# A change to a kernel

A Trainium2 kernel in raw Bass. Each change is traced through the code before it is run; then its result is given, and at the end why.

## The inputs

From the reference program:

~~~python
D_MODEL = 2048
BATCH = 1
SEQ = 256
DEPTH = 1
HEAD_DIM = 64
A_Q_HEADS = 12
A_KV_HEADS = 4
A_GROUP = A_Q_HEADS // A_KV_HEADS
WINDOW = 128
BLOCK = 128
B_HEADS = 12
C_HEADS = 4
C_HEAD_DIM = 128
MEM_TOKENS = 256
N_BRANCHES = 3
A_WIDTH = A_Q_HEADS * HEAD_DIM
A_KV_WIDTH = A_KV_HEADS * HEAD_DIM
B_WIDTH = B_HEADS * HEAD_DIM
C_WIDTH = C_HEADS * C_HEAD_DIM
EPS = 1e-6
NEG = -1e30
IN_SIZES = (A_WIDTH, A_KV_WIDTH, A_KV_WIDTH, A_WIDTH,
            B_WIDTH, B_WIDTH, B_WIDTH, B_WIDTH, B_HEADS,
            C_WIDTH, C_WIDTH,
            N_BRANCHES * D_MODEL)
IN_WIDTH = sum(IN_SIZES)
IN_OFFSETS = tuple(int(o) for o in np.cumsum(IN_SIZES)[:-1])
N_MEM = 256
CONV_WIDTH = D_MODEL // 2
CONV_K = 3
HG_HEADS = 8
HG_KEY_DIM = 128
HG_VAL_DIM = D_MODEL // 2 // HG_HEADS
HG_FWIDTH = HG_HEADS * HG_KEY_DIM
HG_VWIDTH = HG_HEADS * HG_VAL_DIM
HG_CHUNK = 64
LOG_TINY = 1e-30
MEM_HEADS = 4
MEM_HEAD_DIM = D_MODEL // 2 // MEM_HEADS
BRANCH_WIDTH = D_MODEL // 2
def setup_inputs(seed=0):
    out = dict(first_inputs(seed))
    for name, value in second_inputs(seed + 1).items():
        if name != "x":
            out[name + "_2"] = value
    return out
def setup_inputs(seed=0):
    import zlib
    import numpy as np
    out = dict(_drawn_inputs(seed))
    spreads = {}
    factors = {'norm_gain': 6.48,
     'mem_norm_gain': 8.0,
     'q_gain_a': 8.0,
     'k_gain_a': 8.0,
     'sinks_a': 54.904,
     'q_gain_b': 8.0,
     'k_gain_b': 8.0,
     'q_gain_c': 8.0,
     'k_gain_c': 8.0,
     'hg_norm_w_2': 200.0,
     'norm_mix_post_2': 104.276,
     'norm_mem_2': 200.0,
     'norm_ffn_pre_2': 77.742,
     'norm_ffn_post_2': 165.503,
     'conv_ffn_b_2': 200.0,
     'conv_mix_w_2': 4.508,
     'norm_mix_pre_2': 8.0,
     'mem_2': 2.878,
     'w_mem_kv_2': 2.872}
    for name, (base, spread) in spreads.items():
        noise = np.random.default_rng([zlib.crc32(name.encode()), seed]).standard_normal(out[name].shape)
        drawn = base * np.exp(spread * noise) if base else spread * noise
        out[name] = __import__('jax').numpy.asarray(drawn.astype(out[name].dtype))
    for name, factor in factors.items():
        out[name] = (out[name] * factor).astype(out[name].dtype)
    return out
~~~

## The kernel

This version passes the check below. Parts that the changes do not touch are left out, as marked.

~~~python
from contextlib import ExitStack
import numpy as np
import concourse.bass as bass
from concourse import mybir
F32 = mybir.dt.float32
F32R = mybir.dt.float32r
U8 = mybir.dt.uint8
ALU = mybir.AluOpType
ACT = mybir.ActivationFunctionType
AX = mybir.AxisListType.X
P = 128
D = 2048
S = 256
T = S // P
KT = D // P
NB = 512
EPS = 1e-6
# ... lines 18 to 20 left out
HD = 64
AH, AKV, AG = 12, 4, 3
BH = 12
CH, CD = 4, 128
AW, AKW, BW, CW = AH * HD, AKV * HD, BH * HD, CH * CD
# ... lines 26 to 30 left out
BR = D // 2
HH, HK = 8, 128
MH, MD = 4, 256
FF = 5632
FT = FF // P
HQ_AT, MQ_AT, G2_AT = 3 * BR, 7 * BR, 8 * BR
LOG_TINY = float(np.log(np.float32(1e-30)))
LEVELS = [1, 2, 4, 8, 16, 32, 64]
V_NORM, V_MEM, V_MIX, V_MEM2, V_FFN = (0, 0), (0, 16), (0, 32), (0, 48), (0, 64)
V_CONV, V_HG = (0, 80), (0, 104)
# ... lines 41 to 46 left out
def shape_constants():
# ... lines 48 to 51 left out
    before = own + P
# ... lines 53 to 64 left out
class Stage:
    def __init__(self, sem, name, **steps):
        self.steps = steps
        self.sems = {e: sem(f"{name}_{e}") for e in steps}
        self.place = {e: 0 for e in steps}
    def after(self, engine, step, it=0):
        n = self.steps[engine]
        return self.sems[engine], it * len(n) + n.index(step) + 1
    def mark(self, engine, step):
        n = self.steps[engine]
        assert n[self.place[engine]] == step, (n[self.place[engine]], step)
        self.place[engine] = (self.place[engine] + 1) % len(n)
        return self.sems[engine], 1
class Phase:
    def __init__(self, name, times, sizes, before):
        self.name, self.times, self.sizes, self.n = name, times, sizes, len(sizes)
# ... lines 81 to 88 left out
def plan():
# ... lines 90 to 102 left out
    phases, before = {}, None
    for name, times, sizes, blocks in spec:
        before = Phase(name, times, sizes, before)
        before.blocks = blocks
# ... lines 107 to 114 left out
):
# ... lines 116 to 121 left out
    def at(name, offset, shape, dt=F32):
        assert name not in names
        names.add(name)
        return nc.alloc_sbuf_tensor_at(name, [P, *shape], dt, offset=base + offset)
    CHUNK = 2 * NB * 4
    TK = S * 4
# ... lines 128 to 130 left out
    O_AT = CONST_AT + 11776
    W_AT = O_AT + 48 * TK
# ... lines 133 to 137 left out
    oh = at("oh", O_AT, [24, S], F32R)
    ol = at("ol", O_AT + 24 * TK, [24, S], F32R)
# ... lines 140 to 144 left out
    def const(name, shape, dt=F32):
        size = int(np.prod(shape)) * (1 if dt == U8 else 4)
        t = at(name, cursor[0], shape, dt)
        cursor[0] += (size + 31) // 32 * 32
        assert cursor[0] <= O_AT
        return t
# ... lines 151 to 166 left out
    mm = const("mm", [4])
    es = const("es", [8])
    den = const("den", [8])
    rden = const("rden", [8])
# ... lines 171 to 177 stand in the diff
    pc = at("pc", W_AT + 40960, [T, 2 * CW])
    mk1 = at("mk1", W_AT + 49152, [T, 2 * CW])
    x_in = at("x_in", W_AT + 16384, [T, D])
    mem_in = [at("mem_in0", O_AT + 16 * TK, [D]), at("mem_in1", O_AT + 40 * TK, [D])]
# ... lines 182 to 217 left out
    hg = at("hg", W_AT, [4, T, BR])
# ... lines 219 to 225 left out
    d_qt = at("d_qt", O_AT + 22 * TK, [2, S])
    d_kt = at("d_kt", O_AT + 40 * TK, [2, S])
    d_p = at("d_p", O_AT + 42 * TK, [T, S])
    d_pt = at("d_pt", O_AT + 44 * TK, [T, S])
# ... lines 230 to 247 stand in the diff
    gpost = at("gpost", W_AT + 32768, [D])
    F_W = W_AT + 40960
    f_g = at("f_g", F_W, [T, NB])
# ... lines 251 to 257 left out
    tp = [ctx.enter_context(nc.psum_tensor(f"tp{n}", [P, NB], F32)) for n in range(2)]
    sc = [ctx.enter_context(nc.psum_tensor(f"sc{n}", [P, NB], F32)) for n in range(2)]
# ... lines 260 to 274 left out
        return dict(pe=[f"t{n}" for n in range(banks)], act=[f"h{n}" for n in range(banks)],
                    dve=[f"l{n}" for n in range(banks)])
    def norm_stage(name):
        s = split_steps(BANKS)
        return Stage(sem, name, pe=s["pe"], act=[f"sq{n}" for n in range(4 * T)] + ["rt"] + s["act"], dve=["ms", "e", "r", "n0", "n1"] + s["dve"])
# ... lines 280 to 282 left out
    x_norm, x2_norm = (Stage(sem, n, act=[f"sq{k}" for k in range(4 * T)] + ["rt"], dve=["ms", "e", "r"])
                       for n in ("x_norm", "x2_norm"))
# ... lines 285 to 301 left out
    ub_split = Stage(sem, "ub_split", **split_steps(3))
    me_prep = Stage(sem, "me_prep", act=["sq0", "sq1", "rt", "silu"], dve=["ms0", "ms1", "e", "r"])
    me = Stage(sem, "me", pe=["qk", "s", "pt", "o"], act=["q", "k", "p", "pt"], dve=["qn", "kn", "m", "rd", "on", "u"])
    uc_split = Stage(sem, "uc_split", **split_steps(2))
    y1_split = Stage(sem, "y1_split", **split_steps(BANKS))
    y2_split = Stage(sem, "y2_split", **split_steps(BANKS))
    sig_free = sem("sig_free")
    GATES = ("gate_a", "gate_b", "gate_c", "gate_conv", "gate_mem", "gate_hg")
    out1 = Stage(sem, "out1", dve=[f"x{n}" for n in range(4)])
# ... lines 311 to 319 stand in the diff
        if n < len(LEVELS):
            hr_dve += [f"suf{n}", f"pre{n}"]
        if n > 0:
# ... lines 323 to 330 stand in the diff
    ffs = Stage(sem, "ffs", pe=["g0", "g1", "v0", "v1"], act=["ev", "gelu", "h"],
                dve=[f"{k}" for c in range(4) for k in (f"c{c}", f"b{c}1", f"b{c}2")] + ["y", "l"])
    post2 = Stage(sem, "post2", act=["rt"], dve=[f"w{q}" for q in range(4)] + ["ms", "e", "r"] + [f"x{q}" for q in range(4)])
# ... lines 334 to 368 left out
    def positions(ph):
# ... lines 370 to 375 left out
            res.append([block, k, size, False])
            k += size
# ... lines 378 to 383 stand in the diff
        own = lambda k: k
        if name in ("a_proj", "b_proj", "conv_proj", "mq_proj", "hg_proj", "ffn_first", "ffn_up"):
# ... lines 386 to 388 left out
        if name.startswith("gate"):
            if block == 0:
                return xh, xl, own
            first = {"gate_a": 16, "gate_b": 0, "gate_c": 6, "gate_conv": 0, "gate_mem": 16, "gate_hg": 8}[name]
            return oh, ol, lambda k: first + k
        if name == "out":
            return oh, ol, lambda k: OUT_SLOTS[k]
        if name == "out_2":
            return oh, ol, lambda k: OUT2_SLOTS[k]
        if name == "mem_kv_2":
# ... lines 399 to 423 stand in the diff
        engine.drain().then_inc(phase_end, 1)
        if wait:
            engine.wait_ge(*ended(name))
# ... lines 427 to 429 left out
    def _(sp):
        def rows(dst, vec, n, landed=in_const):
            sp.dma_start(dst, vec.rearrange("(r c) -> r c", c=P) if n > 1 else vec).then_inc(landed, 16)
# ... lines 433 to 455 left out
        def load(ph, i, n=1):
# ... lines 457 to 467 left out
        ph = phases["a_proj"]
# ... lines 469 to 511 left out
    def _(pe):
        def mm(o, lhsT, rhs, start=True, stop=True):
            return nc.tensor.matmul(o, lhsT, rhs, start=start, stop=stop)
        def tr(o, in_):
            k = in_.shape[0]
            return nc.tensor.transpose(o, in_, ident[0:k, :])
        def chunk(ph, i, j, pos):
            blk, k0, size, last = pos
# ... lines 520 to 525 left out
            for kk in range(size):
                ks = place(k0 + kk)
                for t in range(T):
                    tok = slice(t * P, (t + 1) * P)
                    o = acc[pair][t][:]
                    end = last and kk == size - 1
# ... lines 532 to 535 left out
        def stream(side, ready=None):
            def body(ph, i):
                for j, pos in enumerate(positions(ph)):
                    if ready:
                        ready(i, j)
                    chunk(ph, i, j, pos)
                    side(i, j)
            return body
        nothing = lambda i, j: None
        def split(st, src, ready, n, kts=None):
            bank = tp[n % 2]
            if n >= 2:
                pe.wait_ge(*st.after("dve", f"l{n - 2}"))
            if ready:
                pe.wait_ge(*ready)
            for kk in range(2):
                for t in range(T):
                    ins = tr(bank[:, kk * S + t * P:kk * S + (t + 1) * P], src(t, (2 * n + kk) * P))
            ins.then_inc(*st.mark("pe", f"t{n}"))
# ... lines 555 to 649 left out
        def forget(i, j):
# ... lines 651 to 675 left out
            if 6 <= j < 9:
                g = j - 6
                pe.wait_ge(*fg.after("act", "p", i))
                if g >= 2:
                    pe.wait_ge(*fg.after("act", f"pt{g - 2}", i))
# ... lines 681 to 691 stand in the diff
                    pe.wait_ge(*st.after("dve", f"l{len(at_) - 1}"))
            return stream(both, have)
        pe.wait_ge(*ua_split.after("dve", "l2"))
        run(pe, "gate_a", stream(late(forget)))
        end_phase(pe, "gate_a", wait=False)
# ... lines 697 to 727 left out
        run(pe, "gate_b", stream(late(memory)),
            first=for_branch(ub_split, lambda t, c: pb[:, t, 3 * BW + c:3 * BW + c + P], fg.after("dve", "u", D // NB - 1),
                             [0, 0, 4], memory_first))
        end_phase(pe, "gate_b", wait=False)
        run(pe, "gate_c", stream(nothing),
            first=for_branch(uc_split, lambda t, c: pc[:, t, CW + c:CW + c + P], me.after("dve", "u", D // NB - 1), [0, 1], nothing))
# ... lines 734 to 748 left out
        def hg_side(i, j):
# ... lines 750 to 772 left out
            if j == 10:
# ... lines 774 to 777 left out
                ins.then_inc(*ma.mark("pe", "pt"))
            if j == 12:
                pe.wait_ge(*ma.after("act", "pt", i))
                for t in range(T):
                    for m in range(T):
# ... lines 783 to 805 stand in the diff
                    ins.then_inc(*hr.mark("pe", "d"))
                if 1 <= j < 8:
# ... lines 808 to 815 left out
                if j == 8:
                    pe.wait_ge(*hr.after("dve", "gr7", it))
                    pe.wait_ge(*hr.after("dve", "mk5", it))
                    mm(sc[0][:, 0:P], h_g[:, 0:P], h_g[:, P:S]).then_inc(*hr.mark("pe", "s7"))
                if j == 9:
                    pe.wait_ge(*hr.after("act", "off", it))
                    pe.wait_ge(*hr.after("dve", "mk6", it))
                    v = lambda t: hg[:, 2, t, bass.ds(it * HK, HK)]
                    mm(sc[1][:, 0:HK], h_sc[:, 0], v(0))
                    mm(sc[1][:, HK:2 * HK], h_off[:], v(0), stop=False)
                    mm(sc[1][:, HK:2 * HK], h_sc[:, 1], v(1), start=False).then_inc(*hr.mark("pe", "o"))
# ... lines 827 to 837 stand in the diff
        def ffn(i, at_, step):
            st, n = ("g", f_g) if step < 2 else ("v", f_v)
            h = step % 2
            pe.wait_ge(*ffs.after("act", "ev", i))
            if step >= 2:
                pe.wait_ge(*ffs.after("dve", f"b{2 * h + 1}2", i))
            for c in range(2):
                for t in range(T):
                    ins = tr(tp[h][:, c * S + t * P:c * S + (t + 1) * P], n[:, t, (2 * h + c) * P:(2 * h + c + 1) * P])
            ins.then_inc(*ffs.mark("pe", f"{st}{h}"))
# ... lines 848 to 855 stand in the diff
            ffn(FT // 4 - 1, 0, step)
        end_phase(pe, "ffn_up", wait=False)
        run(pe, "ffn_down", stream(nothing))
    @block_ctx.scalar
    def _(act):
        def go(o, in_, func=ACT.Copy, **kw):
            return nc.scalar.activation(o, in_, func, **kw)
# ... lines 863 to 867 left out
        def stream(side, skip_last=False):
            def body(ph, i):
                for j in range(ph.n):
                    c = ph.chunk(i, j + LEAD)
                    if not (skip_last and j + LEAD >= ph.n):
                        slot = (ph.c0 + j + LEAD) % RING
                        size = ph.sizes[j + LEAD] if j + LEAD < ph.n else 2
# ... lines 875 to 885 stand in the diff
            return p[0] if p[3] else None
        def split_hi(st, dst, n, gain=None):
            act.wait_ge(*st.after("pe", f"t{n}"))
            for kk in range(2):
                k = 2 * n + kk
                kw = dict(func=ACT.Identity, scale=vcol[:, gain[0], gain[1] + k:gain[1] + k + 1]) if gain else {}
# ... lines 892 to 908 left out
        def stepwise(st, dst, gain=None):
# ... lines 910 to 915 left out
        def norm_stats(st, src, bank):
            for n in range(4 * T):
                square(st, src, bank, n)
            act.wait_ge(*st.after("dve", "e"))
            go(rn[:], rn[:], ACT.Sqrt).then_inc(*st.mark("act", "rt"))
# ... lines 921 to 936 stand in the diff
                both(i, j)
# ... lines 938 to 944 stand in the diff
            convert(c, c, 2, 1)
        def a_side(i, j):
# ... lines 947 to 950 left out
        go_phase("a_proj", a_side, lambda t, i, b: pa[:, t, bass.ds(i * 2 * NB + b * NB, NB)],
                 before=scales(x_norm, lambda t: x_in[:, t], sc[1], rnx), scale=lambda b: rnx)
# ... lines 953 to 980 left out
        go_phase("b_proj", late(window), lambda t, i, b: pb[:, t, bass.ds(i * 2 * NB + b * NB, NB)], scale=lambda b: rnx,
                 peel_first=True)
# ... lines 983 to 1010 left out
        def for_branch(st, dst, at_, side, gain=None):
            def both(i, j):
                if isinstance(i, int) and i == 0 and j in at_:
                    for n in (n for n, k in enumerate(at_) if k == j):
                        split_hi(st, dst, n, gain)
                if side:
                    side(i, j)
            return both
        def gate_side(name, more=None):
# ... lines 1020 to 1033 stand in the diff
                for what, dst, bank in (("q", b_qt, tp[0]), ("k", b_kt, tp[1])):
                    act.wait_ge(*fg.after("pe", what, i))
                    kw = lambda w: dict(func=ACT.Identity, scale=gqk[0:w, 1:2]) if what == "q" else {}
                    go(dst[:, 0], bank[:, 0:S], **kw(P))
                    go(dst[0:HD, 1], bank[0:HD, S:2 * S], **kw(HD)).then_inc(*fg.mark("act", what))
# ... lines 1039 to 1054 left out
        for n, src in enumerate((pc, mk1)):
# ... lines 1056 to 1099 left out
        def hg_side(i, j):
            if j == -1:
                go(cb_st[:], cv[:, 0, :, bass.ds(i * 2 * P, 2 * P)]).then_inc(*conv.mark("act", "cb"))
            if j == 4:
                act.wait_ge(*conv.after("dve", "y", i))
                for n in range(2):
                    ins = go(oh[:, bass.ds(i * 2 + n, 1)].rearrange("p a b -> p (a b)"), v_tm[:, n])
                ins.then_inc(*conv.mark("act", "h"))
                go(d_q[:], mq[:, :, bass.ds(i * MD, MD)], ACT.Copy, scale=MD ** -0.5).then_inc(*ma.mark("act", "sq"))
                go(d_k[:], mk2[:, :, bass.ds(i * MD, MD)]).then_inc(*ma.mark("act", "sk"))
            if j == 5:
                for what, dst, bank in (("q", d_qt, tp[0]), ("k", d_kt, tp[1])):
                    act.wait_ge(*ma.after("pe", what, i))
                    go(dst[:].rearrange("p a b -> p (a b)"), bank[:]).then_inc(*ma.mark("act", what))
            if j == 8:
                act.wait_ge(*ma.after("dve", "m", i))
                for t in range(T):
                    ins = go(d_p[:, t], sc[0][:, t * S:(t + 1) * S], ACT.Exp, bias=nmax[:, t:t + 1], accum_out=den[:, t:t + 1])
                ins.then_inc(*ma.mark("act", "p"))
            if j == 10:
# ... lines 1120 to 1150 stand in the diff
                if j < 8:
                    n = j
# ... lines 1153 to 1159 stand in the diff
                    go(e[1], pre[1], ACT.Exp).then_inc(*hr.mark("act", f"er{n}"))
                if j == 8:
                    act.wait_ge(*hr.after("pe", "s7", it))
                    go(h_off[:], sc[0][:, 0:P]).then_inc(*hr.mark("act", "off"))
# ... lines 1164 to 1184 stand in the diff
            def side(i, j):
                ph = ph_of[0]
                blk = ends(ph, j)
# ... lines 1188 to 1190 left out
                if i or blk:
                    last = (i, blk - 1) if blk else (i - 1, ph.blocks - 1)
# ... lines 1193 to 1206 left out
        def ffn_ev(i, blk, ph):
            act.wait_ge(chunk_done, ph.chunk(i, KT // 2 * (blk + 1) - 1) + 1)
            for t in range(T):
                go((f_g, f_v)[blk][:, t], acc[blk][t][:], ACT.Identity, scale=rnf[:, t:t + 1]).then_inc(acc_free[blk], 1)
        def ffn_up(first, ph):
            def side(i, j):
                if not first:
                    x2_scales(i, j)
# ... lines 1215 to 1221 stand in the diff
                if j == 15:
                    ffn_ev(i, 1, ph)
                    act.drain().then_inc(*ffs.mark("act", "ev"))
# ... lines 1225 to 1239 left out
        ph_of[0] = ph = phases["ffn_down"]
        k = keep(ffe, ff)
        stream(k)(ph, 0)
        stream(k, skip_last=True)(ph, 1)
# ... lines 1244 to 1246 left out
    def _(dve):
# ... lines 1248 to 1252 left out
        def stream(side, skip_last=False):
            def body(ph, i):
                for j in range(ph.n):
                    if not (skip_last and j + LEAD >= ph.n):
                        size = ph.sizes[j + LEAD] if j + LEAD < ph.n else 2
                        convert(ph.chunk(i, j + LEAD), (ph.c0 + j + LEAD) % RING, size)
                    side(i, j)
            return body
        nothing = lambda i, j: None
        def split_lo(st, dst, hi_of, n, gain=None):
            dve.wait_ge(*st.after("act", f"h{n}"))
            for kk in range(2):
                k = 2 * n + kk
                src, h = tp[n % 2][:, kk * S:(kk + 1) * S], hi_of(k).bitcast(F32)
# ... lines 1267 to 1284 left out
        def over(ap, shape):
            return ap.unsqueeze(len(ap.shape)).to_broadcast(shape)
# ... lines 1287 to 1297 left out
        def stepwise(st, dst, hi_of, gain=None):
# ... lines 1299 to 1410 left out
        def for_branch(st, dst, hi_of, at_, side, gain=None):
            def both(i, j):
                if isinstance(i, int) and i == 0 and j in at_:
                    for n in (n for n, k in enumerate(at_) if k == j):
                        split_lo(st, dst, hi_of, n, gain)
                if side:
                    side(i, j)
            return both
        def gate_side(ph, y, first, more=None):
            def side(i, j):
                if more:
                    more(i, j)
                if j != ph.n - 1:
                    return
                dve.wait_ge(acc_free[0], 2 * ph.use(i, 0) + T)
                dve.wait_ge(chunk_done, ph.chunk(i, j) + 1)
                for t in range(T):
                    v.tensor_tensor(sig[:, t], sig[:, t], acc[1][t][:], ALU.mult).then_inc(acc_free[1], 1)
                for t in range(T):
                    dve.wait_ge(acc_free[1], 2 * ph.use(i, 1) + t + 1)
                    col = y[:, t, bass.ds(i * NB, NB)]
                    if first:
                        v.tensor_copy(col, sig[:, t]).then_inc(sig_free, 1)
                    else:
                        v.tensor_tensor(col, col, sig[:, t], ALU.add).then_inc(sig_free, 1)
            return side
        def forget(i, j):
            if j == -1:
                for what, dst, col, h0 in (("qn", b_qn, 0, 0), ("kn", b_kn, BW, BH)):
                    src = pb[:, :, bass.ds(i * AG * HD + col, AG * HD)].rearrange("p t (h d) -> p t h d", d=HD)
# ... lines 1441 to 1501 left out
        body = stream(gate_side(phases["gate_b"], y1, False, for_branch(
# ... lines 1503 to 1505 left out
        body = stream(gate_side(phases["gate_c"], y1, False, for_branch(
# ... lines 1507 to 1510 left out
        def out_side(i, j):
# ... lines 1512 to 1517 left out
            blk, _, _, last = positions(ph)[j]
# ... lines 1519 to 1538 left out
        def hg_side(i, j):
# ... lines 1540 to 1562 left out
            if j == 7:
                dve.wait_ge(*ma.after("pe", "s", i))
                v.tensor_reduce(nmax[:, 0:T], sc[0][:].rearrange("p (t m) -> p t m", t=T), AX, ALU.max, negate=True).then_inc(*ma.mark("dve", "m"))
            if j == 9:
                dve.wait_ge(*ma.after("act", "p", i))
                v.reciprocal(rden[:, 0:T], den[:, 0:T]).then_inc(*ma.mark("dve", "rd"))
            if j == 12:
                dve.wait_ge(*ma.after("pe", "o", i))
# ... lines 1571 to 1603 stand in the diff
                q = qt[:, bass.ds(it, 1)].rearrange("p a b -> p (a b)")
                if j == 0:
# ... lines 1606 to 1608 left out
                if j < 8:
# ... lines 1610 to 1617 left out
                    v.tensor_tensor(g[0], e[0], halves(h_k[:], s)[0], ALU.mult).then_inc(*hr.mark("dve", f"gl{n}"))
                    dve.wait_ge(*hr.after("act", f"er{n}", it))
                    v.tensor_tensor(g[1], e[1], halves(q, s)[1], ALU.mult).then_inc(*hr.mark("dve", f"gr{n}"))
                    if n < len(LEVELS):
                        shape = [P, S // (2 * s), s]
                        v.tensor_tensor(suf[0], suf[0], pre[1][:, :, s - 1:s].to_broadcast(shape), ALU.add).then_inc(*hr.mark("dve", f"suf{n}"))
                        dve.wait_ge(*hr.after("dve", f"suf{n}", it))
                        v.tensor_tensor(pre[1], pre[1], pre[0][:, :, s - 1:s].to_broadcast(shape), ALU.add).then_inc(*hr.mark("dve", f"pre{n}"))
# ... lines 1626 to 1656 stand in the diff
        def gain_block(st, kept, src, gain, b):
            dve.wait_ge(*kept.after("act", f"m{b}{T - 1}"))
            part = src[:, :, b * NB:(b + 1) * NB]
            v.tensor_tensor(part, part, gain[:, b * NB:(b + 1) * NB].unsqueeze(1).to_broadcast([P, T, NB]), ALU.mult).then_inc(*st.mark("dve", f"w{b}"))
        def post(st, ph, src, res):
            dve.wait_ge(acc_free[1], 2 * ph.use(ph.times - 1, ph.blocks - 1) + T)
            v.tensor_reduce(rn[:], ss4[:], AX, ALU.add).then_inc(*st.mark("dve", "ms"))
# ... lines 1664 to 1703 left out
        def ffn_lo(i):
            dve.wait_ge(*ffs.after("act", "h", i))
            k = bass.ds(i * 4, 4)
            v.tensor_tensor(fl[:, k], f_a[:], fh[:, k].bitcast(F32), ALU.subtract).then_inc(*ffs.mark("dve", "l"))
# ... lines 1708 to 1716 stand in the diff
        run(dve, "ffn_up", stream(ffn_side))
        last = FT // 4 - 1
# ... lines 1719 to 1723 left out
        ph = phases["ffn_down"]
# ... lines 1725 to 1729 left out
        stream(down_side, skip_last=True)(ph, 1)
# ... lines 1731 to 1749 left out
~~~

## The check

Each version is built for the chip and then run in the instruction-level simulator with its race detector on. The run must end, and the outputs must be finite and agree with the reference within bounds. A version can fail by a data race, a semaphore race, a deadlock, NaN or inf, wrong values, a read of memory that it has not written, or a refusal by the build. The simulator fills memory that was never written with NaN and refuses most reads of bytes that still belong to an earlier tile.

## Change 1, to the kernel above

~~~diff
--- before.py
+++ after.py
@@ -171,7 +171,7 @@
     cq = const("cq", [T, BH])
     logf = const("logf", [T, BH])
     tf = const("tf", [T, BH])
-    ssk = const("ssk", [8])
+    h_ss = const("h_ss", [HH, T])
     ident = kc[:, K_ID:K_ID + P]
     pa = at("pa", W_AT, [T, A_COLS])
     pb = at("pb", W_AT + 16384, [T, 4 * BW])
@@ -230,18 +230,12 @@
     qt = at("qt", W_AT + 32768, [HH, S])
     zt = at("zt", W_AT + 40960, [HH, S])
     H_AT, H2_AT = O_AT + 8 * TK, O_AT + 32 * TK
-    h_a = at("h_a", H_AT, [S])
-    h_l = at("h_l", H_AT + 1024, [S])
-    h_pre = at("h_pre", H_AT + 2048, [S])
-    h_suf = at("h_suf", H_AT + 3072, [S])
-    h_k = at("h_k", H_AT + 4096, [S])
-    h_e = at("h_e", H_AT + 5120, [S])
-    h_g = at("h_g", H_AT + 6144, [S])
-    h_sc = at("h_sc", H2_AT, [T, P])
-    h_off = at("h_off", H2_AT + 1024, [P])
-    h_o = at("h_o", H2_AT + 1536, [T, HK])
-    h_ls = at("h_ls", H2_AT + 2560, [S])
-    h_d = at("h_d", H2_AT + 3584, [S])
+    h_l, h_pre, h_suf, h_k, h_ls, h_d, h_kz, h_e = (
+        at(n, H_AT + TK * k, [S]) for k, n in enumerate(("h_l", "h_pre", "h_suf", "h_k", "h_ls", "h_d", "h_kz", "h_e")))
+    h_g = at("h_g", H2_AT, [S])
+    h_sc = at("h_sc", H2_AT + TK, [T, P])
+    h_off = at("h_off", H2_AT + 2 * TK, [P])
+    h_sq = at("h_sq", H2_AT + 3 * TK, [T, HK])
     y2 = at("y2", W_AT, [T, D])
     mix = at("mix", W_AT, [T, D])
     x2 = at("x2", W_AT + 16384, [T, D])
@@ -311,9 +305,10 @@
     conv = Stage(sem, "conv", pe=["u", "b"], act=["cb", "h"], dve=["u", "c0", "c1", "c2", "y", "l"])
     ma = Stage(sem, "ma", pe=["q", "k", "s", "pt", "o"], act=["sq", "sk", "q", "k", "p", "pt"], dve=["m", "rd", "u"])
     ym_split = Stage(sem, "ym_split", **split_steps(4))
-    hg_prep = Stage(sem, "hg_prep", pe=[f"t{n}" for n in range(8)], act=[f"t{n}" for n in range(8)] + ["silu"])
+    hg_prep = Stage(sem, "hg_prep", pe=[f"t{n}" for n in range(8)], act=[f"t{n}" for n in range(8)])
     LV = range(len(LEVELS))
-    hp = Stage(sem, "hp", act=["e1", "l1", "e2", "l2", "k"], dve=["a", "ls", "d0", "d", "lf", "lf0", "kz", "k"])
+    hp1 = Stage(sem, "hp1", act=["e1", "l1"], dve=["a"])
+    hp2 = Stage(sem, "hp2", act=["e2", "k", "l2"], dve=["ls", "d0", "d", "kz", "lf", "lf0", "k"])
     hr_dve = ["dg"]
     for n in range(len(LEVELS) + 1):
         hr_dve += [f"gl{n}", f"gr{n}"]
@@ -323,8 +318,9 @@
             hr_dve += [f"mk{n - 1}"]
     hr = Stage(
         sem, "hr", pe=["d"] + [f"s{n}" for n in LV] + ["s7", "o"],
-        act=[f"e{k}{n}" for n in range(8) for k in "lr"] + ["off", "sq0", "sq1", "rt"],
-        dve=hr_dve + ["e", "r", "on", "u"])
+        act=[f"e{k}{n}" for n in range(8) for k in "lr"] + ["off", "sq0", "sq1"],
+        dve=hr_dve + ["u"])
+    hn = Stage(sem, "hn", act=["rt"], dve=["e", "r"] + [f"n{n}" for n in range(4)])
     yb_split = Stage(sem, "yb_split", **split_steps(4))
     mixs, ffe = (Stage(sem, n, act=[f"m{b}{t}" for b in range(4) for t in range(T)]) for n in ("mixs", "ffe"))
     post1 = Stage(sem, "post1", act=["rt"], dve=[f"w{q}" for q in range(4)] + ["ms", "e", "r"] + [f"x{q}" for q in range(4)])
@@ -378,6 +374,7 @@
         for j, r in enumerate(res):
             r[3] = j + 1 == len(res) or res[j + 1][0] != r[0]
         return res
+    HEAD_PAIRS = {1: [0], 2: [1], 3: [2], 4: [3], 5: [4, 5], 6: [6, 7]}
     OUT_SLOTS = [*range(10, 24), 0, 1]
     OUT2_SLOTS = [*range(0, 8), *range(16, 24)]
     def stationary(name, block):
@@ -399,25 +396,26 @@
             return m2h, m2l, own
         return fh, fl, own
     block_ctx = ctx.enter_context(nc.Block())
-    def run(engine, name, body, first=None, last=None):
+    def run(engine, name, body, first=None, last=None, lasts=1):
         ph = phases[name]
         begin, end = 0, ph.times
         if first or ph.c0 == 0:
             (first or body)(ph, 0)
             begin = 1
         if last:
-            end -= 1
+            end -= lasts
         if end - begin == 1:
             body(ph, begin)
         elif end > begin:
             with engine.Fori(begin, end) as i:
                 body(ph, i)
         if last:
-            last(ph, end)
+            for i in range(end, ph.times):
+                last(ph, i)
     def late(side):
         return lambda i, j: side(i, j - 1)
     ENDS = ["a_proj", "b_proj", "c_proj", "gate_a", "gate_b", "gate_c", "out", "mem_kv_2", "conv_proj",
-            "mq_proj", "hg_proj", "hg_prep", "gate_conv", "gate_mem", "gate_hg", "out_2", "ffn_up"]
+            "mq_proj", "hg_proj", "gate_conv", "gate_mem", "gate_hg", "out_2", "ffn_up"]
     def ended(name):
         return phase_end, 3 * (ENDS.index(name) + 1)
     def end_phase(engine, name, wait=True):
@@ -681,11 +679,11 @@
                 for b in range(3):
                     ins = tr(tp[g % 2][:, b * P:(b + 1) * P], b_s[:, g, b])
                 ins.then_inc(*fg.mark("pe", f"pt{g}"))
-        def for_branch(st, src, ready, at_, side):
+        def for_branch(st, src, ready, at_, side, ready_of=None):
             def both(i, j):
                 if j in at_:
                     for n in (n for n, k in enumerate(at_) if k == j):
-                        split(st, src, ready, n)
+                        split(st, src, ready_of(n) if ready_of else ready, n)
                 side(i, j)
             def have(i, j):
                 if j == KT // 2:
@@ -783,23 +781,30 @@
                         ins = mm(sc[1][:, t * MD:(t + 1) * MD], d_pt[:, m, t * P:(t + 1) * P],
                                  mv2[:, m, bass.ds(i * MD, MD)], start=(m == 0), stop=(m == T - 1))
                 ins.then_inc(*ma.mark("pe", "o"))
-        run(pe, "hg_proj", stream(late(hg_side)))
+        def hg_all(i, j):
+            hg_side(i, j - 1)
+            if not isinstance(i, int):
+                return
+            for n in HEAD_PAIRS.get(j, []):
+                if n >= 2:
+                    pe.wait_ge(*hg_prep.after("act", f"t{n - 2}"))
+                else:
+                    pe.wait_ge(*ma.after("dve", "u", i - 1))
+                    pe.wait_ge(*ma.after("act", "p", i - 1))
+                for h in range(2):
+                    for t in range(T):
+                        c = (2 * (n % 4) + h) * HK
+                        ins = tr(sc[n % 2][:, h * S + t * P:h * S + (t + 1) * P], hg[:, n // 4, t, c:c + P])
+                ins.then_inc(*hg_prep.mark("pe", f"t{n}"))
+            if j == 7:
+                pe.wait_ge(*hg_prep.after("act", "t7"))
+        run(pe, "hg_proj", stream(hg_all), last=stream(hg_all))
         end_phase(pe, "hg_proj", wait=False)
-        pe.wait_ge(*ma.after("dve", "u", HH // 2 - 1))
-        for n in range(8):
-            if n >= 2:
-                pe.wait_ge(*hg_prep.after("act", f"t{n - 2}"))
-            for h in range(2):
-                for t in range(T):
-                    c = (2 * (n % 4) + h) * HK
-                    ins = tr(sc[n % 2][:, h * S + t * P:h * S + (t + 1) * P], hg[:, n // 4, t, c:c + P])
-            ins.then_inc(*hg_prep.mark("pe", f"t{n}"))
-        end_phase(pe, "hg_prep", wait=False)
         def recur(first):
             def side(i, j):
                 it = i + first
                 if j == 0:
-                    pe.wait_ge(*hp.after("dve", "k", it))
+                    pe.wait_ge(*hp2.after("dve", "k", it))
                     for t in range(T):
                         ins = mm(sc[0][:, t * P:(t + 1) * P], h_k[:, t * P:(t + 1) * P],
                                  qt[:, bass.ds(it, 1), t * P:(t + 1) * P].rearrange("p a b -> p (a b)"))
@@ -827,11 +832,11 @@
             return side
         run(pe, "gate_conv", stream(recur(0)))
         end_phase(pe, "gate_conv", wait=False)
-        run(pe, "gate_mem", stream(recur(4)), last=stream(recur(4)),
+        run(pe, "gate_mem", stream(recur(4)), last=stream(recur(4)), lasts=2,
             first=for_branch(ym_split, lambda t, c: mq[:, t, c:c + P], ma.after("dve", "u", HH // 2 - 1), [0, 1, 2, 3], recur(4)))
         end_phase(pe, "gate_mem", wait=False)
         run(pe, "gate_hg", stream(nothing),
-            first=for_branch(yb_split, lambda t, c: hg[:, 3, t, c:c + P], hr.after("dve", "u", HH - 1), [0, 1, 2, 3], nothing))
+            first=for_branch(yb_split, lambda t, c: hg[:, 3, t, c:c + P], None, [2, 3, 4, 5], nothing, lambda n: hn.after("dve", f"n{n}")))
         end_phase(pe, "gate_hg", wait=False)
         run(pe, "out_2", stepwise(y2_split, lambda t, c: y2[:, t, c:c + P], lambda n: gate_used("gate_hg", n // 2), nothing))
         end_phase(pe, "out_2", wait=False)
@@ -848,8 +853,8 @@
         def ffn_side(i, j):
             if j in (0, 1):
                 ffn(i, j, j)
-            if j in (3, 4):
-                ffn(i, j, j - 1)
+            if j in (4, 5):
+                ffn(i, j, j - 2)
         run(pe, "ffn_first", stepwise(x2_split, lambda t, c: x2[:, t, c:c + P], lambda n: post1.after("dve", f"x{n // 2}"), nothing))
         run(pe, "ffn_up", stream(ffn_side))
         for step in range(4):
@@ -875,11 +880,11 @@
                         convert(c, slot, size, i * (ph.n // RING) + ((ph.c0 + j + LEAD) // RING + 1))
                     side(i, j)
             return body
-        def evacuate(ph, i, blk, dst, scale=None):
+        def evacuate(ph, i, blk, dst, scale=None, func=None):
             j = max(k for k, p in enumerate(positions(ph)) if p[0] == blk)
             act.wait_ge(chunk_done, ph.chunk(i, j) + 1)
             for t in range(T):
-                kw = dict(func=ACT.Identity, scale=scale[:, t:t + 1]) if scale is not None else {}
+                kw = dict(func=ACT.Identity, scale=scale[:, t:t + 1]) if scale is not None else dict(func=func) if func else {}
                 go(dst(t), acc[blk % 2][t][:], **kw).then_inc(acc_free[blk % 2], 1)
         def ends(ph, j):
             p = positions(ph)[j]
@@ -921,16 +926,17 @@
         def head_root(st, n):
             act.wait_ge(*st.after("dve", "e"))
             go(ssh[:, :, 0:n], ssh[:, :, 0:n], ACT.Sqrt).then_inc(*st.mark("act", "rt"))
-        def into(dst, scale):
+        def into(dst, scale, func):
             def side(i, j):
                 blk = ends(ph_of[0], j)
                 if blk is not None:
-                    evacuate(ph_of[0], i, blk, lambda t: dst(t, i, blk), scale(blk))
+                    evacuate(ph_of[0], i, blk, lambda t: dst(t, i, blk), scale(blk), func(i))
             return side
         ph_of = [None]
-        def go_phase(name, side=None, dst=None, skip_last=False, peel_first=False, peel_last=False, before=None, scale=lambda b: None):
+        def go_phase(name, side=None, dst=None, skip_last=False, peel_first=False, peel_last=0, before=None, scale=lambda b: None,
+                     func=lambda i: None):
             ph_of[0] = phases[name]
-            both = into(dst, scale) if dst else (lambda i, j: None)
+            both = into(dst, scale, func) if dst else (lambda i, j: None)
             def all_(i, j):
                 if before:
                     before(i, j)
@@ -938,7 +944,7 @@
                 if side:
                     side(i, j)
             body = stream(all_, skip_last)
-            run(act, name, body, first=body if peel_first else None, last=body if peel_last else None)
+            run(act, name, body, first=body if peel_first else None, last=body if peel_last else None, lasts=peel_last)
         act.wait_ge(*setup.after("dve", "vn"))
         x_hi = stepwise(x_split, lambda k: xh[:, k], V_NORM)
         for c in range(LEAD):
@@ -1020,14 +1026,14 @@
             gates_before = GATES.index(name) * (D // NB)
             def side(i, j):
                 ph = ph_of[0]
+                if more:
+                    more(i, j)
                 if j == KT // 2 - 1:
                     act.wait_ge(chunk_done, ph.chunk(i, j) + 1)
                     act.wait_ge(sig_free, i * T + (1 + T * gates_before))
                     for t in range(T):
                         kw = dict(scale=rnx[:, t:t + 1]) if name in ("gate_a", "gate_b", "gate_c") else {}
                         go(sig[:, t], acc[0][t][:], ACT.Sigmoid, **kw).then_inc(acc_free[0], 1)
-                if more:
-                    more(i, j)
             return side
         def forget(i, j):
             if j == 0:
@@ -1120,31 +1126,48 @@
                 act.wait_ge(*ma.after("pe", "pt", i))
                 go(d_pt[:].rearrange("p a b -> p (a b)"), tp[0][:]).then_inc(*ma.mark("act", "pt"))
         act.wait_ge(out_x1, 16)
-        go_phase("hg_proj", late(hg_side), lambda t, i, b: hg[:, i, t, b * NB:(b + 1) * NB])
+        def gates_first(it, step):
+            if step == "e1":
+                act.wait_ge(*hp1.after("dve", "a", it))
+                go(h_l[:], h_l[:], ACT.Exp, scale=-1.0).then_inc(*hp1.mark("act", "e1"))
+            else:
+                act.wait_ge(*hp1.after("act", "e1", it))
+                go(h_l[:], h_l[:], ACT.Ln, bias=1.0).then_inc(*hp1.mark("act", "l1"))
+        def gates_second(it, step):
+            if step == "e2":
+                act.wait_ge(*hp2.after("dve", "d", it))
+                go(h_d[:], h_d[:], ACT.Exp, scale=-1.0).then_inc(*hp2.mark("act", "e2"))
+            elif step == "k":
+                act.wait_ge(*hp2.after("dve", "kz", it))
+                go(h_kz[:], h_kz[:], ACT.Exp).then_inc(*hp2.mark("act", "k"))
+            else:
+                act.wait_ge(*hp2.after("act", "e2", it))
+                go(h_d[:], h_d[:], ACT.Ln, bias=1.0).then_inc(*hp2.mark("act", "l2"))
+        def hg_all(i, j):
+            hg_side(i, j - 1)
+            if not isinstance(i, int):
+                return
+            for n in HEAD_PAIRS.get(j, []):
+                if n == 0:
+                    act.wait_ge(*conv.after("dve", "u", i))
+                act.wait_ge(*hg_prep.after("pe", f"t{n}"))
+                dst = (qt if n < 4 else zt)[:, 2 * (n % 4):2 * (n % 4) + 2].rearrange("p a b -> p (a b)")
+                go(dst, sc[n % 2][:], ACT.Silu if n < 4 else ACT.Copy).then_inc(*hg_prep.mark("act", f"t{n}"))
+            if j == 10:
+                gates_first(0, "e1")
+                gates_first(0, "l1")
+            if j == 12:
+                for step in ("e2", "k", "l2"):
+                    gates_second(0, step)
+            if j == 14:
+                gates_first(1, "e1")
+                gates_first(1, "l1")
+        go_phase("hg_proj", hg_all, lambda t, i, b: hg[:, i, t, b * NB:(b + 1) * NB], peel_last=1,
+                 func=lambda i: ACT.Silu if isinstance(i, int) else None)
         end_phase(act, "hg_proj")
-        for n in range(8):
-            act.wait_ge(*hg_prep.after("pe", f"t{n}"))
-            dst = (qt if n < 4 else zt)[:, 2 * (n % 4):2 * (n % 4) + 2].rearrange("p a b -> p (a b)")
-            go(dst, sc[n % 2][:], ACT.Silu if n < 4 else ACT.Copy).then_inc(*hg_prep.mark("act", f"t{n}"))
-        go(hg[:, 3], hg[:, 3], ACT.Silu).then_inc(*hg_prep.mark("act", "silu"))
-        end_phase(act, "hg_prep")
         def halves(tensor, s):
             v = tensor.rearrange("p (n two s) -> p n two s", two=2, s=s)
             return v[:, :, 0], v[:, :, 1]
-        def gates_of(it, j):
-            if j == 8:
-                act.wait_ge(*hp.after("dve", "a", it))
-                go(h_l[:], h_a[:], ACT.Exp, scale=-1.0).then_inc(*hp.mark("act", "e1"))
-                act.wait_ge(*hp.after("act", "e1", it))
-                go(h_l[:], h_l[:], ACT.Ln, bias=1.0).then_inc(*hp.mark("act", "l1"))
-            if j == 9:
-                act.wait_ge(*hp.after("dve", "d", it))
-                go(h_d[:], h_d[:], ACT.Exp, scale=-1.0).then_inc(*hp.mark("act", "e2"))
-                act.wait_ge(*hp.after("act", "e2", it))
-                go(h_d[:], h_d[:], ACT.Ln, bias=1.0).then_inc(*hp.mark("act", "l2"))
-            if j == 10:
-                act.wait_ge(*hp.after("dve", "kz", it))
-                go(h_k[:], h_k[:], ACT.Exp).then_inc(*hp.mark("act", "k"))
         def recur(first):
             def side(i, j):
                 it = i + first
@@ -1153,7 +1176,7 @@
                     s = (LEVELS + [P])[n]
                     e, pre, suf = halves(h_e[:], s), halves(h_pre[:], s), halves(h_suf[:], s)
                     if n == 0:
-                        act.wait_ge(*hp.after("dve", "lf0", it))
+                        act.wait_ge(*hp2.after("dve", "lf0", it))
                     else:
                         act.wait_ge(*hr.after("dve", f"pre{n - 1}", it))
                     go(e[0], suf[0], ACT.Exp).then_inc(*hr.mark("act", f"el{n}"))
@@ -1164,21 +1187,30 @@
                 if j == 9:
                     act.wait_ge(*hr.after("pe", "o", it))
                     for t in range(T):
-                        go(h_e[:, 0:HK], sc[1][:, t * HK:(t + 1) * HK], ACT.Square, accum_out=ssk[:, t:t + 1]).then_inc(*hr.mark("act", f"sq{t}"))
-                        act.wait_ge(*hr.after("act", f"sq{t}", it))
-                    act.wait_ge(*hr.after("dve", "e", it))
-                    go(ssk[:, 0:T], ssk[:, 0:T], ACT.Sqrt).then_inc(*hr.mark("act", "rt"))
-                if not (isinstance(it, int) and it == HH - 1):
-                    gates_of(it + 1, j)
+                        go(h_sq[:, t], sc[1][:, t * HK:(t + 1) * HK], ACT.Square,
+                           accum_out=h_ss[:, bass.ds(it, 1), t:t + 1].rearrange("p a b -> p (a b)")).then_inc(*hr.mark("act", f"sq{t}"))
+                after = lambda n: not (isinstance(it, int) and it + n >= HH)
+                if j == 3 and after(2):
+                    gates_first(it + 2, "e1")
+                if j == 4 and after(1):
+                    gates_second(it + 1, "e2")
+                if j == 5 and after(1):
+                    gates_second(it + 1, "k")
+                if j == 8 and after(1):
+                    gates_second(it + 1, "l2")
+                if j == 8 and after(2):
+                    gates_first(it + 2, "l1")
             return side
-        for j in range(8, 11):
-            gates_of(0, j)
         go_phase("gate_conv", gate_side("gate_conv", recur(0)))
         end_phase(act, "gate_conv")
         go_phase("gate_mem", gate_side("gate_mem", for_branch(ym_split, lambda k: oh[:, 16 + k], [0, 1, 2, 3], recur(4))),
-                 peel_first=True, peel_last=True)
+                 peel_first=True, peel_last=2)
         end_phase(act, "gate_mem")
-        go_phase("gate_hg", gate_side("gate_hg", for_branch(yb_split, lambda k: oh[:, 8 + k], [0, 1, 2, 3], None, V_HG)), peel_first=True)
+        def norm_heads(i, j):
+            if isinstance(i, int) and j == 0:
+                act.wait_ge(*hn.after("dve", "e"))
+                go(h_ss[:], h_ss[:], ACT.Sqrt).then_inc(*hn.mark("act", "rt"))
+        go_phase("gate_hg", gate_side("gate_hg", for_branch(yb_split, lambda k: oh[:, 8 + k], [2, 3, 4, 5], norm_heads, V_HG)), peel_first=True)
         end_phase(act, "gate_hg", wait=False)
         y2_hi = stepwise(y2_split, lambda k: oh[:, OUT2_SLOTS[k]])
         def keep(st, dst):
@@ -1215,7 +1247,7 @@
                     x2_hi(i, j)
                 if first and j == 3:
                     ffn_act(i)
-                if first and j == 6:
+                if first and j == 7:
                     ffn_hi(i)
                 if j == 7:
                     ffn_ev(i, 0, ph)
@@ -1571,33 +1603,44 @@
                 dve.wait_ge(*ma.after("dve", "rd", i))
                 v.tensor_tensor(mq[:, :, bass.ds(i * MD, MD)], sc[1][:].rearrange("p (t d) -> p t d", t=T),
                                 over(rden[:, 0:T], [P, T, MD]), ALU.mult).then_inc(*ma.mark("dve", "u"))
-        run(dve, "hg_proj", stream(late(hg_side)))
-        end_phase(dve, "hg_proj")
-        end_phase(dve, "hg_prep")
         def halves(tensor, s):
             w = tensor.rearrange("p (n two s) -> p n two s", two=2, s=s)
             return w[:, :, 0], w[:, :, 1]
-        def gates_of(it, j):
+        def gates_first(it):
             z = zt[:, bass.ds(it, 1)].rearrange("p a b -> p (a b)")
-            if j == 8:
-                v.scalar_tensor_tensor(h_a[:], z, -1.0, z, ALU.mult, ALU.max).then_inc(*hp.mark("dve", "a"))
+            v.scalar_tensor_tensor(h_l[:], z, -1.0, z, ALU.mult, ALU.max).then_inc(*hp1.mark("dve", "a"))
+        def gates_second(it):
+            z = zt[:, bass.ds(it, 1)].rearrange("p a b -> p (a b)")
+            dve.wait_ge(*hp1.after("act", "l1", it))
+            v.scalar_tensor_tensor(h_ls[:], z, 0.0, h_l[:], ALU.min, ALU.subtract).then_inc(*hp2.mark("dve", "ls"))
+            dve.wait_ge(*hp2.after("dve", "ls", it))
+            v.tensor_scalar(h_d[:], h_ls[:], LOG_TINY, None, ALU.subtract).then_inc(*hp2.mark("dve", "d0"))
+            dve.wait_ge(*hp2.after("dve", "d0", it))
+            v.scalar_tensor_tensor(h_d[:], h_d[:], -1.0, h_d[:], ALU.mult, ALU.max).then_inc(*hp2.mark("dve", "d"))
+            v.tensor_tensor(h_kz[:], h_ls[:], z, ALU.subtract).then_inc(*hp2.mark("dve", "kz"))
+        def gates_third(it):
+            dve.wait_ge(*hp2.after("act", "l2", it))
+            v.scalar_tensor_tensor(h_pre[:], h_ls[:], LOG_TINY, h_d[:], ALU.max, ALU.add).then_inc(*hp2.mark("dve", "lf"))
+            dve.wait_ge(*hp2.after("dve", "lf", it))
+            v.memset(h_suf[:], 0.0)
+            v.tensor_scalar(h_pre[:], h_pre[:], 0.0, None, ALU.min).then_inc(*hp2.mark("dve", "lf0"))
+            v.tensor_scalar(h_k[:], h_kz[:], 1e-30, HK ** -0.5, ALU.subtract, ALU.mult).then_inc(*hp2.mark("dve", "k"))
+        def hg_all(i, j):
+            hg_side(i, j - 1)
+            if not isinstance(i, int):
+                return
             if j == 9:
-                dve.wait_ge(*hp.after("act", "l1", it))
-                v.scalar_tensor_tensor(h_ls[:], z, 0.0, h_l[:], ALU.min, ALU.subtract).then_inc(*hp.mark("dve", "ls"))
-                dve.wait_ge(*hp.after("dve", "ls", it))
-                v.tensor_scalar(h_d[:], h_ls[:], LOG_TINY, None, ALU.subtract).then_inc(*hp.mark("dve", "d0"))
-                dve.wait_ge(*hp.after("dve", "d0", it))
-                v.scalar_tensor_tensor(h_d[:], h_d[:], -1.0, h_d[:], ALU.mult, ALU.max).then_inc(*hp.mark("dve", "d"))
-            if j == 10:
-                dve.wait_ge(*hp.after("act", "l2", it))
-                v.scalar_tensor_tensor(h_pre[:], h_ls[:], LOG_TINY, h_d[:], ALU.max, ALU.add).then_inc(*hp.mark("dve", "lf"))
-                dve.wait_ge(*hp.after("dve", "lf", it))
-                v.memset(h_suf[:], 0.0)
-                v.tensor_scalar(h_pre[:], h_pre[:], 0.0, None, ALU.min).then_inc(*hp.mark("dve", "lf0"))
-                v.tensor_tensor(h_k[:], h_ls[:], z, ALU.subtract).then_inc(*hp.mark("dve", "kz"))
+                dve.wait_ge(*hg_prep.after("act", "t7"))
+                dve.wait_ge(*ma.after("pe", "k", i))
+                gates_first(0)
             if j == 11:
-                dve.wait_ge(*hp.after("act", "k", it))
-                v.tensor_scalar(h_k[:], h_k[:], 1e-30, HK ** -0.5, ALU.subtract, ALU.mult).then_inc(*hp.mark("dve", "k"))
+                gates_second(0)
+            if j == 13:
+                gates_first(1)
+                gates_third(0)
+        body = stream(hg_all)
+        run(dve, "hg_proj", body, last=body)
+        end_phase(dve, "hg_proj")
         def recur(first):
             def side(i, j):
                 it = i + first
@@ -1626,31 +1669,40 @@
                     if n >= 1:
                         v.copy_predicated(h_sc[:], lmask[:, n - 1].unsqueeze(1).to_broadcast([P, T, P]),
                                           sc[n % 2][:, 0:T * P].rearrange("p (t k) -> p t k", t=T)).then_inc(*hr.mark("dve", f"mk{n - 1}"))
+                after = lambda n: not (isinstance(it, int) and it + n >= HH)
+                if j == 1 and after(1):
+                    gates_second(it + 1)
+                if j == 2 and after(2):
+                    gates_first(it + 2)
                 if j == 9:
                     dve.wait_ge(*hr.after("act", "sq1", it))
-                    v.tensor_scalar(ssk[:, 0:T], ssk[:, 0:T], 1.0 / HK, EPS, ALU.mult, ALU.add).then_inc(*hr.mark("dve", "e"))
-                    dve.wait_ge(*hr.after("act", "rt", it))
-                    v.reciprocal(ssk[:, 0:T], ssk[:, 0:T]).then_inc(*hr.mark("dve", "r"))
-                    dve.wait_ge(*hr.after("dve", "r", it))
-                    o = sc[1][:, 0:T * HK].rearrange("p (t d) -> p t d", t=T)
-                    v.tensor_tensor(h_o[:], o, over(ssk[:, 0:T], [P, T, HK]), ALU.mult).then_inc(*hr.mark("dve", "on"))
-                    dve.wait_ge(*hr.after("dve", "on", it))
                     u = hg[:, 3, :, bass.ds(it * HK, HK)]
-                    v.tensor_tensor(u, h_o[:], u, ALU.mult).then_inc(*hr.mark("dve", "u"))
-                if not (isinstance(it, int) and it == HH - 1):
-                    gates_of(it + 1, j)
+                    v.tensor_tensor(u, sc[1][:, 0:T * HK].rearrange("p (t d) -> p t d", t=T), u, ALU.mult).then_inc(*hr.mark("dve", "u"))
+                if j == 10 and after(1):
+                    gates_third(it + 1)
             return side
-        for j in range(8, 12):
-            gates_of(0, j)
         dve.wait_ge(sig_free, 1)
         run(dve, "gate_conv", stream(gate_side(phases["gate_conv"], y2, True, recur(0))))
         end_phase(dve, "gate_conv")
         body = stream(gate_side(phases["gate_mem"], y2, False, for_branch(
             ym_split, lambda k: ol[:, 16 + k], lambda k: oh[:, 16 + k], [0, 1, 2, 3], recur(4))))
-        run(dve, "gate_mem", body, first=body, last=body)
+        run(dve, "gate_mem", body, first=body, last=body, lasts=2)
         end_phase(dve, "gate_mem")
+        def norm_heads(i, j):
+            if not isinstance(i, int):
+                return
+            if j == 0:
+                v.tensor_scalar(h_ss[:], h_ss[:], 1.0 / HK, EPS, ALU.mult, ALU.add).then_inc(*hn.mark("dve", "e"))
+                dve.wait_ge(*hn.after("act", "rt"))
+                v.reciprocal(h_ss[:], h_ss[:]).then_inc(*hn.mark("dve", "r"))
+                dve.wait_ge(*hn.after("dve", "r"))
+            if 1 <= j < 5:
+                n = j - 1
+                u = hg[:, 3, :, n * 2 * HK:(n + 1) * 2 * HK].rearrange("p t (h d) -> p t h d", d=HK)
+                r = h_ss[:, 2 * n:2 * n + 2].rearrange("p h t -> p t h")
+                v.tensor_tensor(u, u, over(r, [P, T, 2, HK]), ALU.mult).then_inc(*hn.mark("dve", f"n{n}"))
         body = stream(gate_side(phases["gate_hg"], y2, False, for_branch(
-            yb_split, lambda k: ol[:, 8 + k], lambda k: oh[:, 8 + k], [0, 1, 2, 3], None, V_HG)))
+            yb_split, lambda k: ol[:, 8 + k], lambda k: oh[:, 8 + k], [2, 3, 4, 5], norm_heads, V_HG)))
         run(dve, "gate_hg", body, first=body)
         end_phase(dve, "gate_hg", wait=False)
         y2_lo = stepwise(y2_split, lambda k: ol[:, OUT2_SLOTS[k]], lambda k: oh[:, OUT2_SLOTS[k]])
@@ -1708,9 +1760,9 @@
         def ffn_side(i, j):
             if j in (1, 2):
                 ffn_conv(i, j - 1)
-            if j == 5:
+            if j == 6:
                 ffn_mul(i)
-            if j == 6:
+            if j == 7:
                 ffn_lo(i)
         run(dve, "ffn_first", stream(first_side))
         dve.wait_ge(out_x2, 16)
~~~

### Trace

1. Hunks in order.
- `ssk` becomes `h_ss` [8, 2].
- The h_ buffers are laid out again: eight 1024-byte rows from slot 8 (in TK units from O_AT), and h_g, h_sc, h_off, h_sq from slot 32. h_kz and h_sq are new; h_a and h_o go.
- Stages: hg_prep loses "silu", hp splits into hp1 and hp2, hr loses its norm steps, hn is new.
- HEAD_PAIRS is added, `run` gains `lasts`, ENDS loses "hg_prep".
- PE: `ready_of`; head transposes into sc[0], sc[1] move into the last hg_proj trip; gate_mem peels two trips; yb_split moves to j 2..5; ffn "v" steps move to j 4, 5.
- ACT: evacuate takes `func`; `more` runs before the Sigmoid; gates_first and gates_second; Square into h_sq and h_ss; norm_heads; ffn_hi at j 7.
- DVE: three gate functions, unnormalised `u`, norm_heads, ffn_mul at 6, ffn_lo at 7.

2. Space and names. Slots 8..15 hold h_l to h_e, slots 32..35 hold h_g to h_sq. These equal ol[8..11] (24+8) and oh[8..15], which yb_split writes only in gate_hg, after `end_phase(act, "gate_mem")` and the DVE twin. h_ss takes 64 bytes against 32; the constant total cannot be formed. All 16 columns of h_ss are written by `accum_out` for it 0..7 before hn "e". The lines in `recur` left out cannot be checked for h_a or h_o.

3. Trips. `hg[:, i, ...]` has 4 trips and c0 is not 0, so 0..2 run in Fori and trip 3 is the only int: Silu lands on hg[:, 3] alone. The transposes read hg[:, 0] and hg[:, 1], written in trips 0 and 1. ACT marks ma "p" of trip 2 after those evacuations, and PE waits `ma.after("act", "p", i - 1)`. That wait closes the read.

4. sc banks in trip 3. t0 and t1 wait on ma dve "u" and act "p" of trip 2, the last readers of sc[1] and sc[0]. Later tn wait act t(n-2). `pe.wait_ge(*hg_prep.after("act", "t7"))` at j 7 precedes the score matmul, which DVE reads at hg_side j 7, stream j 8; the PE line itself is left out. ACT does t6, t7 at j 6, after its q, k copies. No cycle shows.

5. qt and zt. ACT waits conv "u" of trip 3 before writing qt, and DVE waits act "t7" before reading zt. What aliases W_AT+32768 is left out. The wait `ma.after("pe", "k", i)` guards the slot 8 buffers against the read of `mk2` into d_k; the place of `mk2` is left out too.

6. Mark order. hp2 DVE: ls, d0, d, kz, then lf, lf0, k; ACT: e2, k, l2. In hg_proj: DVE a(0) j 9, ACT e1, l1 j 10, DVE second(0) j 11, ACT j 12, DVE a(1) and third(0) j 13, ACT j 14. In recur it=0: second(1) j 1, a(2) j 2, ACT e1(2) j 3, e2(1) j 4, k(1) j 5, l2(1) and l1(2) j 8, third(1) j 10. For it=6, after(2) is false; for it=7 both are. gate_mem has 4 trips: first gives it 4, `end - begin == 1` gives it 5 as an int, the lasts give 6 and 7. Each stage completes 8 rounds.

7. h_l. `gates_first` on DVE writes h_l with no wait. At j 13, a(1) overwrites what ls(0) read on DVE; `dve.wait_ge(*hp2.after("dve", "ls", it))` came earlier, and l1(0) was waited before ls(0). In recur, second(it+1) at j 1 carries both waits before a(it+2) at j 2. ACT e1 waits a, l1 waits e1. Ordered throughout.

8. h_d. d0(it+1) overwrites what lf(it) read; `hp2.after("dve", "lf", it)` was waited. ACT e2 waits d, l2 waits e2, lf waits l2. The chain is whole.

9. h_kz: is the DVE read ordered after the ACT write? The old code had `dve.wait_ge(*hp.after("act", "k", it))`; it is removed. gates_third waits only "l2". On the ACT semaphore e2=1, k=2, l2=3 per round, so it waits 3·it+3, which needs the increments of e2, k and l2 together; round it+1 cannot increment, since e2(it+1) waits on d(it+1), issued later on DVE. All three increments fire on completion, so k is complete. Closed by the count. The next write kz(it+1) follows the read by DVE "k"(it); in recur the waits on d0 count every earlier increment of that semaphore, "k" included. h_ls is closed the same way: ls(1) follows kz(0), and the lf wait covers it.

10. h_pre, h_suf, h_k in third(it+1) at j 10. ACT readers el7, er7 were waited by DVE at j 7 (er7 printed). PE "d"(it) reads h_k; DVE's "dg" step needs it, in lines left out. gl7 reads h_k on DVE; at j 9 DVE waits act sq1, behind pe "o", behind gr7, which counts gl7. In the old code the order was similar but is here proven by that chain. The memset of h_suf carries no increment of its own; el0 waits lf0 on the next instruction, unchanged.

11. h_sq and sc[1]. The self-wait between the Squares is gone, but sq0 and sq1 now write h_sq[:, 0] and h_sq[:, 1], and different h_ss columns. The accumulator outputs back to back match the form at `den[:, t:t + 1]`; the Trainium skill does not say more on it. Reuse of h_sq at it+1 waits pe "o"(it+1), behind mk6(it+1) on DVE, which follows DVE's wait on sq1(it). DVE reads sc[1] after sq1, so the two engines do not share the bank, which the Trainium skill's "PSUM — Partial Sum Buffer" forbids. PE's next write of sc[1], at it+1, waits on gr marks later than "u"(it) on the same semaphore; the line is left out.

12. `more` before the Sigmoid. In recur at j 7 ACT runs el7, er7 first; they need pre6 from DVE j 6, independent of sig. No new cycle.

13. hn. e follows end_phase "gate_mem", which drains ACT. ACT rt waits e at j 0, r waits rt, and n0..n3 follow the wait on r. PE split n at j 2+n waits hn n{n}; src columns (2n+kk)·128 are exactly those n{n} scaled. DVE at j 2: split_lo(0) needs n0 from j 1, then n1 is issued; j 4 issues n3 before j 5. ACT's int test holds only for i=0 if trips 1..3 are in Fori, which they are. Values: o·r·silu is kept, reordered.

14. FFN. DVE order stays conv, y (6), l (7); ACT gelu 3, h 7, then ffn_ev at 7. PE "v" at 4, 5 precedes y at 6. f_g is overwritten at j 7 after h, behind y. Order matches the stage lists. The first trip's offsets are left out.

15. Weighing. No printed line shows a fault. The riskiest access is the h_kz read in gates_third, closed by `dve.wait_ge(*hp2.after("act", "l2", it))` through the count. Residual risk lies in the earlier writes to qt, zt and slots 8..15 during hg_proj, whose aliases are left out. The forecast is a pass.

Verdict before the run: it passes the check (chance of passing: 66 in 100).

### Result

The version passed the check.

## Why change 1 passed

A near version read memory that it had not written, or went out of bounds:

~~~text
RuntimeError: Attempt to read data for sbuf tensor h_ss_152 (id: 109) accessed memory that's potentially conflicting with
  - ol_55 (line 125, 
~~~

From that version to this one:

~~~diff
--- before.py
+++ after.py
@@ -172,5 +172,5 @@
     logf = const("logf", [T, BH])
     tf = const("tf", [T, BH])
-    ssk = const("ssk", [8])
+    h_ss = const("h_ss", [HH, T])
     ident = kc[:, K_ID:K_ID + P]
     pa = at("pa", W_AT, [T, A_COLS])
@@ -237,5 +237,4 @@
     h_off = at("h_off", H2_AT + 2 * TK, [P])
     h_sq = at("h_sq", H2_AT + 3 * TK, [T, HK])
-    h_ss = at("h_ss", H2_AT + 4 * TK, [HH, T])
     y2 = at("y2", W_AT, [T, D])
     mix = at("mix", W_AT, [T, D])
~~~

The most fragile place is the lifetime of `h_ss`. The other h_ buffers alias `oh` and `ol` and are dead once gate_mem ends. `h_ss` is read on into gate_hg, while yb_split fills `ol[:, 8 + k]`. The rule comes from the code and the message: the bytes of a buffer still to be read must not be written through another tensor in the meantime. `h_ss = const("h_ss", [HH, T])` keeps it, since `assert cursor[0] <= O_AT` puts it below `oh` and `ol`.

The near version had `at("h_ss", H2_AT + 4 * TK, [HH, T])`: slot 32+4 = 36 in TK units from O_AT. `ol` starts at slot 24, so this is `ol[:, 12]`, k = 4, split n = 2, placed at j 4 by `[2, 3, 4, 5]`. In DVE's `for_branch`, `split_lo` runs before `side(i, j)`. At j 4 `ol[:, 12]` is therefore written first, and `norm_heads` with n = 3 then reads `h_ss[:, 6:8]`.

The message names h_ss_152 against ol_55 but no instruction, so this read is likely the one refused. On a chip, heads 6 and 7 would be scaled by `ol` data (not run).

The trace in hindsight. Steps 2, 9 and 13 carried the forecast: dead aliases, the count 3·it+3 covering "k", and the hn order. The lifetime of `h_ss` was missed: step 2 checked its size and writers, step 13 its waits, and neither asked whether yb_split could overwrite it. Step 15 ranked the h_kz read riskiest instead.

Left-out lines or a guess carried step 3 ("c0 is not 0"), step 4 (position of the score matmul), step 5 (aliases of qt, zt, slots 8..15), steps 10 and 11 ("dg", PE's next sc[1] write) and step 14. The build settles the constant space and leftover h_a or h_o names; the pass settles the orderings and aliases for the simulator, not the chip.

To carry over. When a step is deferred into a later phase, as the head norm into gate_hg, convert the offset of each buffer it still reads into slots of the aliasing tensor. Then compare its last read, trip by trip and in issue order, with that phase's first write to those slots.
